# A change to a kernel

A Trainium2 kernel in raw Bass. Each change is traced through the code before it is run; then its result is given, and at the end why.

## The inputs

From the reference program:

~~~python
D_MODEL = 1024
BATCH = 1
SEQ = 256
DEPTH = 1
CTX_LEN = 256
GRID_W = 64
POOL_WINDOWS = (2, 4, 8, 16)
POOL_GROUPS = len(POOL_WINDOWS)
POOL_GROUP_DIM = 128
POOL_WIDTH = POOL_GROUPS * POOL_GROUP_DIM
GLA_HEADS = 4
GLA_DK = D_MODEL // 2
GLA_DV = D_MODEL
GLA_HK = GLA_DK // GLA_HEADS
GLA_HV = GLA_DV // GLA_HEADS
GLA_GATE_RANK = 16
GLA_GATE_NORMALIZER = 16.0
GLA_CHUNK = 64
N_BRANCHES = 2
IN_WIDTHS = (POOL_WIDTH, GLA_DK, GLA_DK, GLA_DV, GLA_DV, N_BRANCHES * D_MODEL, 2 * GLA_GATE_RANK)
IN_SPLITS = tuple(int(s) for s in np.cumsum(IN_WIDTHS)[:-1])
D_IN = int(sum(IN_WIDTHS))
N_GROUPS = 4
EXPERTS_PER_GROUP = 8
N_EXPERTS = N_GROUPS * EXPERTS_PER_GROUP
TOP_K_IN_GROUP = 2
D_EXPERT = D_MODEL // 2
MOD_CHUNKS = 6
EPS = 1e-6
DEPTH_2 = 2
HEAD_DIM = 64
N_MIXERS = 2
MOBA_HEADS = 16
MOBA_BLOCK = 256
MOBA_TOPK = 3
MOBA_Q_CHUNK = 32
DIL_GROUPS = ((128, 1), (512, 4), (2048, 16))
DIL_HEADS_PER_GROUP = 4
DIL_HEADS = DIL_HEADS_PER_GROUP * len(DIL_GROUPS)
def setup_inputs(seed=0):
    out = dict(first_inputs(seed))
    for name, value in second_inputs(seed + 1).items():
        if name != "x":
            out[name + "_2"] = value
    return out
def setup_inputs(seed=0):
    import zlib
    import numpy as np
    out = dict(_drawn_inputs(seed))
    spreads = {}
    factors = {'c_ctx': 3.33,
     'norm1_g': 3.456,
     'gla_a2_f': 3.613,
     'gla_a2_b': 3.747,
     'gla_onorm_g': 6.762,
     'pool_scale': 3.187,
     'router_grp_b': 64.0,
     'router_exp_b': 64.0,
     'norm2_g': 8.0}
    for name, (base, spread) in spreads.items():
        noise = np.random.default_rng([zlib.crc32(name.encode()), seed]).standard_normal(out[name].shape)
        drawn = base * np.exp(spread * noise) if base else spread * noise
        out[name] = jnp.asarray(drawn.astype(out[name].dtype))
    for name, factor in factors.items():
        out[name] = (out[name] * factor).astype(out[name].dtype)
    return out
~~~

## The kernel

This version passes the check below. Parts that the changes do not touch are left out, as marked.

~~~python
import numpy as np
import concourse.bass as bass
from concourse import mybir
from contextlib import ExitStack
P = 128
D = 1024
KT = D // P
T = 256
TT = T // P
CH = 64
NCH = T // CH
NH = 4
# ... lines 13 to 25 left out
ALPHA = 4.0 ** 0.25
# ... lines 27 to 31 left out
def constants():
# ... lines 33 to 35 left out
    parts = {
# ... lines 37 to 43 left out
    parts["cos"] = np.tile(np.cos(ang).astype(np.float32).T, (4, 1))
    parts["sin"] = np.tile(np.sin(ang).astype(np.float32).T, (4, 1))
# ... lines 46 to 74 left out
CONST_AT, _ = constants()
# ... lines 76 to 94 left out
MODS = (0, 2, 1, 3)
# ... lines 96 to 113 left out
def bank_plan():
# ... lines 115 to 144 left out
    for l in range(2):
        order += [("xT", (2 * l + 1, i), "V") for i in range(4)]
        order += [(f"ff{l}", (i, j), "V") for i in range(FF // 256) for j in range(2)]
# ... lines 148 to 161 left out
PARTS = {8: 2}
SLOT_OF, NTH, BEFORE, _held = [], [], [], {}
for _n, (_name, _s) in enumerate(SLABS):
    if _name == "moe":
        _slot = AHEAD_SLOTS[_s] if _s < AHEAD else SECOND_SLOTS.get(_s, TURN_SLOTS[_s % len(TURN_SLOTS)])
    elif _n < SLAB_AT["moe", 0]:
# ... lines 168 to 170 left out
    SLOT_OF.append(_slot)
    NTH.append(_held.get(_slot, (0, None))[0] + 1)
    BEFORE.append(_held.get(_slot, (0, None))[1])
# ... lines 174 to 187 left out
HALF_AT = {key: n for n, key in enumerate(HALVES)}
WB, FB = 2, 3
SUMMED = [h for h, (name, _, _) in enumerate(HALVES) if name == "w_o" or name[:-1] in ("proj", "ff_out")]
BUF_OF, PRIOR, _in = [], [], {}
for _h, (_name, _s, _u) in enumerate(HALVES):
    if _h < MIXER_HALVES:
        _buf = "m", {MIXER_HALVES - 2: WB, MIXER_HALVES - 1: 0}.get(_h, _h % WB)
    elif _name[:3] == "ff_":
        _buf = "w", (_h - HALF_AT[f"ff_in{_name[-1]}", 0, 0] + (2, 0)[int(_name[-1])]) % FB
    elif (_name, _s, _u) == ("proj1", 1, 0):
# ... lines 198 to 200 left out
    BUF_OF.append(_buf[1])
    PRIOR.append(_in.get(_buf))
    _in[_buf] = _h
BANK_AT = {(name, i): n for n, (name, i, _) in enumerate(_ORDER)}
OWNER = [o for _, _, o in _ORDER]
def build(nc, a, out):
# ... lines 207 to 213 left out
    with ctx:
        def sem(name):
            return ctx.enter_context(nc.semaphore(name))
        def sb(name, shape):
            return ctx.enter_context(nc.sbuf_tensor(name, shape, F32))
# ... lines 219 to 231 left out
        def at(o, *dims):
# ... lines 233 to 238 left out
            return v.rearrange(f"p ({names}) -> p {names}", **{f"x{i}": d for i, d in enumerate(dims)})
        def split_at(name, o, *dims):
            t = nc.alloc_sbuf_tensor_at(name, [P, int(np.prod(dims))], F32R, offset=arena_at + 4 * o)
            names = " ".join(f"x{i}" for i in range(len(dims)))
            return t[:, :].rearrange(f"p ({names}) -> p {names}", **{f"x{i}": d for i, d in enumerate(dims)})
# ... lines 244 to 305 left out
        xlo, xhi = xboth[:, 0, :, :], xboth[:, 1, :, :]
# ... lines 307 to 310 left out
        hres = at(20 * K1, TT, D)
        rsum_ = at(22 * K1, TT, D)
        ln_mix = at(38 * K1, 2, D)
        ln_mlp = at(40 * K1, 2, D)
# ... lines 315 to 358 left out
        lsum = sb("lsum", [P, TT, 2])
        nmean = sb("nmean", [P, TT])
# ... lines 361 to 374 left out
        over = sb("over", [P, TT, NE])
        n_over = sb("n_over", [P, 2])
        flag = ctx.enter_context(nc.sbuf_tensor("flag", [P, 1], mybir.dt.int32))
        nmax = sb("nmax", [P, TT, MOBA_H])
        ssum = sb("ssum", [P, TT, MOBA_H])
        share = sb("share", [P, TT, MOBA_H])
        least = sb("least", [P, TT, DIL_SLOTS])
        total = sb("total", [P, TT, DIL_SLOTS])
        RB = 4
        OPENED = 2
        ROUTER_BLOCKS = 3
        KEPT = {1: (0,), 2: (2,), 3: (2,), 4: (2,)}
        ring = ctx.enter_context(nc.psum_tensor("ring", [P, RB, 512], F32))
        acc = ctx.enter_context(nc.psum_tensor("acc", [P, TT, D], F32))
        consts_in = sem("consts_in")
        lr_in = sem("gate_rank_weights_in")
        pool_in = sem("pool_weights_in")
        router_in = sem("router_weights_in")
        ident_in = sem("identity_in")
        values_half_in = sem("first_half_of_third_value_slab_in")
# ... lines 395 to 415 left out
        ln_in = [sem("mix_norm_rows_in"), sem("mlp_norm_rows_in")]
        summed = sem("accumulated_half_done")
        acc_full = sem("token_tile_accumulated")
        column_done = sem("first_columns_of_second_tile_accumulated")
# ... lines 420 to 426 left out
        v_step = sem("vector_step")
        a_step = sem("scalar_step")
        names = "x1_ready part_ready part_high part_low bc_zero ones_ready tmp_ready base_ready ssq_ready lstd_ready centred_sum ht_ready hid_ready hlow_ready hsq_ready hhi_ready hlo_ready chi_ready clo_ready prehi_ready prelo_ready pre_used kT_done kc_done kT_ready ghi_ready glo_ready yhi_ready ylo_ready mlow_ready gated mixed zhi_ready zlo_ready abs_ready L_ready lr_ones whi_ready split_ready xhi_ready xlo_ready atthi_ready chosen_ready flag_ready pick_ready put_ready dcol_ready dsilu_scaled scol_zero scol_ready square_ready nstd_ready tn_ready mod_ready c_ready exp1_ready lr_part keys_ready cross_ready h_ready ez_ready ostd_ready on_ready z_ready lg_diff rexp_ready comb_ready ssq_half out_stored eps_ready ttok_ready gain_ready s1_ready hidT_ready put_done projected rope_read rot_ready value_ready scored masked max_ready exp_ready turned_done pT_ready weighted_done att_ready share_diff share_exp scaled_ready crossed_done attlo_ready".split()
        G = {n: sem(n) for n in names}
# ... lines 431 to 449 left out
        def finished(h):
# ... lines 451 to 461 left out
            return bank_full, BANK_AT[f"ff{l}", (i, 1)] + 1
        def half_of(h):
# ... lines 464 to 470 left out
            elif name == "pool_br":
# ... lines 472 to 477 left out
            elif BUF_OF[h] < WB:
# ... lines 479 to 497 left out
        def kT_bank(i):
            return acc[:, 0, 512 * i:512 * i + 512]
        def kc_bank(tt):
            return acc[:, 1, 512 * tt:512 * tt + 512]
# ... lines 502 to 522 left out
        def product_bank(i):
            return acc[:, 0, 512 * (i % 2):512 * (i % 2) + 512]
        def output_bank(l):
            return ring[:, 0, :] if l == 0 else acc[:, 1, 0:512]
        def cross_bank(l, g):
            return ring[:, 1 if l == 0 else 1 + g, :]
        def slab_freed(n):
# ... lines 530 to 536 left out
            if (name, s, 0) in HALF_AT:
                return G["split_ready"], max(h for h, (nm, s_, _) in enumerate(HALVES) if (nm, s_) == (name, s)) + 1
# ... lines 539 to 542 left out
            elif s in MODS:
# ... lines 544 to 573 left out
        def _(sp):
            def load(n, src):
                if BEFORE[n] is not None:
# ... lines 577 to 586 left out
            def load_expert(n, j, e):
# ... lines 588 to 594 left out
                elif SLOT_OF[n] in PARTS:
                    for i, part in enumerate(parted):
# ... lines 597 to 606 left out
            for (name, s), n in SLAB_AT.items():
# ... lines 608 to 614 left out
                if (name, s) == ("w_in", 1):
                    sp.wait_ge(G["bc_zero"], 4)
                    for j, dst in enumerate((bc_g1, bc_sh2, bc_gain2, bc_g2)):
# ... lines 618 to 671 left out
                elif name != "moe":
                    load(n, slab_source(name, s))
                    for l in range(2):
                        if n == SLAB_AT[f"qkv{l}", 0] + RING:
                            if l:
                                sp.wait_ge(G["ht_ready"], 4 * 4)
# ... lines 678 to 688 left out
                elif 3 <= s < looped or s >= looped + per * (TURNS - 3) and s != 3 * NE - 2:
# ... lines 690 to 703 left out
                    elif SLOT_OF[n] == 9:
                        sp.wait_ge(G["ht_ready"], 4)
# ... lines 706 to 735 left out
            for i in range(4):
                tt, q = divmod(i, 2)
                sp.wait_ge(G["ht_ready"], 4 * 5 + i + 1)
                f = slice(512 * q, 512 * q + 512)
                sp.dma_start(out[0][tt * P:(tt + 1) * P, f], hres[:, tt, f]).then_inc(G["out_stored"], 16)
# ... lines 741 to 751 left out
        def _(act):
            n_step = [0]
            def link(ins):
                n_step[0] += 1
                ins.then_inc(a_step, 1)
                act.wait_ge(a_step, n_step[0])
# ... lines 758 to 812 left out
            for n, (src, name) in enumerate(((ctok, "ctx"), (xtok, "x"))):
                act.wait_ge(tokens_in[name], 16)
                for tt in range(TT):
                    i = TT * n + tt
                    act.activation(squares[i], src[:, tt, :], ACT.Square, accum_out=nss[:, i:i + 1]).then_inc(G["square_ready"], 1)
# ... lines 818 to 870 left out
            for half in range(2):
                act.activation(ez[half], ez[half], ACT.Exp, scale=-1.0).then_inc(G["exp1_ready"], 1)
            pre_hi(3)
            for half in range(2):
                act.wait_ge(G["exp1_ready"], half + 1)
                act.activation(ez[half], ez[half], ACT.Ln, bias=1.0).then_inc(G["ez_ready"], 1)
# ... lines 877 to 985 left out
            def token_std(n, tt, src, dst, eps, bias=0.0):
                act.activation(dst, src, ACT.Square, bias=bias, accum_out=lss[:, tt:tt + 1]).then_inc(G["ssq_ready"], 1)
# ... lines 988 to 992 left out
            def residual_square(tt, q, n):
# ... lines 994 to 997 left out
                act.activation(at(44 * K1 + 512 * tt, 512), xres[:, tt, f], ACT.Square, accum_out=lsum[:, tt, q:q + 1]).then_inc(G["ssq_half"], 1)
            def residual_std(tt):
                act.wait_ge(G["ssq_half"], tt + 3)
                act.activation(lss[:, tt:tt + 1], lsum[:, tt, 0:1], ACT.Identity, bias=lsum[:, tt, 1:2]).then_inc(G["ssq_ready"], 1)
# ... lines 1002 to 1019 left out
            for tt in range(TT):
                act.wait_ge(G["ht_ready"], 2 * tt + 2)
# ... lines 1022 to 1058 left out
            def x_high(n, i):
                tt, q = divmod(i, 2)
                b = take("xT", (n, i)).rearrange("p (k t) -> p k t", k=4)
                act.activation(xhi[:, 4 * q:4 * q + 4, tt * P:(tt + 1) * P], b, ACT.Copy).then_inc(G["xhi_ready"], 1)
            def layer_std(n, tt):
                act.wait_ge(G["centred_sum"], TT * (n - 1) + tt + 1)
# ... lines 1065 to 1073 left out
            for l in range(2):
# ... lines 1075 to 1085 left out
                def exps(g, j):
# ... lines 1087 to 1089 left out
                    act.activation(sc[:, j, P:SC_W], sc[:, j, P:SC_W], ACT.Exp, bias=nmax[:, 1, h:h + 1],
                                   accum_out=ssum[:, 1, h:h + 1]).then_inc(G["exp_ready"], 1)
# ... lines 1092 to 1194 left out
        def _(dve):
            n_step = [0]
            def link(ins):
                n_step[0] += 1
                ins.then_inc(v_step, 1)
                dve.wait_ge(v_step, n_step[0])
# ... lines 1201 to 1203 left out
            def step(ins):
                ins.then_inc(v_step, 1)
                n_step[0] += 1
# ... lines 1207 to 1275 left out
            for q in range(2):
# ... lines 1277 to 1285 left out
                for kt in range(4 * q, 4 * q + 4):
                    dve.tensor_scalar(x_mod[:, kt, :], xT[:, kt, :], scale1[:, 0, kt:kt + 1], mod[:, kt, 0:1], ALU.mult, ALU.add).then_inc(G["h_ready"], 1)
# ... lines 1288 to 1316 left out
            for half in range(2):
                dve.wait_ge(G["ez_ready"], half + 1)
                for st in (2 * half, 2 * half + 1):
                    v = L[:, 2 * st:2 * st + 2, :]
                    dve.tensor_tensor(v, v, ez[half][:, 2 * (st % 2):2 * (st % 2) + 2, :], ALU.subtract).then_inc(G["L_ready"], 1)
# ... lines 1322 to 1363 left out
            dve.wait_ge(v_step, n_step[0])
# ... lines 1365 to 1391 left out
            for h in range(NH):
# ... lines 1393 to 1401 left out
                dve.wait_ge(v_step, n_step[0])
                for k in range(2):
                    dve.tensor_tensor(cross[:, h % 2, k, P * k:P * k + P], diagonal[:, 0, k, :], diagonal[:, 1, k, :], ALU.add).then_inc(G["cross_ready"], 1)
# ... lines 1405 to 1420 left out
            link(dve.reciprocal(orstd[:, :, :], orstd[:, :, :]))
# ... lines 1422 to 1426 left out
            def parts_added(name, i):
                c = pair_step(name, i)
                for j in range(2):
# ... lines 1430 to 1432 left out
                    dve.tensor_tensor(s, b[:, T:2 * T], s, ALU.add).then_inc(freed["V"], 1)
# ... lines 1434 to 1458 left out
            for i in range(8):
# ... lines 1460 to 1469 left out
                if i == 3:
                    dve.wait_ge(bc2_in, 16)
                    moved(dve, "mod_bc", 9)
                    link(dve.scalar_tensor_tensor(bc_gain2, bc_gain2, 1.0, bc_n2, ALU.add, ALU.mult))
                if i == 4:
                    on_diagonal = at(31 * K1, KT, P)
                    moved(dve, "mod_bc", 7)
                    link(dve.tensor_tensor(on_diagonal, bc_sh2.rearrange("p (k f) -> p k f", k=KT), ident.unsqueeze(1).to_broadcast([P, KT, P]), ALU.mult))
                    link(dve.tensor_reduce(shift2, on_diagonal, AX.X, ALU.add))
                if i == 5:
                    weighted_shift = at(31 * K1, KT, NG + NE)
                    dve.wait_ge(router_in, 16 * 4)
                    link(dve.tensor_tensor(weighted_shift, w_rt, shift2.unsqueeze(2).to_broadcast([P, KT, NG + NE]), ALU.mult))
                    link(dve.tensor_reduce(base, weighted_shift.rearrange("p k e -> p e k"), AX.X, ALU.add))
                    b_ = base[0:NG + NE, :]
                    dve.scalar_tensor_tensor(b_, ident[0:NG + NE, 0:NG + NE], rb[:, 0:1], b_, ALU.mult, ALU.add).then_inc(G["base_ready"], 1)
# ... lines 1486 to 1496 left out
            for i in range(4):
# ... lines 1498 to 1503 left out
                dve.tensor_tensor(z, z, v, ALU.add).then_inc(G["z_ready"], 1)
# ... lines 1505 to 1508 left out
            def rstd(n, tt):
                dve.wait_ge(G["lstd_ready"], TT * n + tt + 1)
                link(dve.reciprocal(lrstd[:, tt:tt + 1], lstd[:, tt:tt + 1]))
            def summed_tile(n, tt):
                if tt == 0:
                    dve.wait_ge(acc_full, n + 1)
                else:
                    last = ("w_o", 1, 1) if n == 0 else HALVES[HALF_AT[f"ff_in{n // 2}", 0, 0] - 1] if n % 2 else (f"ff_out{n // 2 - 1}", FF // 512 - 1, 1)
                    dve.wait_ge(*finished(HALF_AT[last]))
            half = [slice(512 * q, 512 * q + 512) for q in range(2)]
            moved(dve, "mod_bc", 11)
            dve.wait_ge(x_again, 16)
            def residual_of_mixer(tt, q):
                f = half[q]
                link(dve.tensor_tensor(tmp[:, tt, f], acc[:, tt, f], bc_g1[:, f], ALU.mult))
                dve.tensor_tensor(xres[:, tt, f], tmp[:, tt, f], xres[:, tt, f], ALU.add).then_inc(G["x1_ready"], 1)
            def gained(tt, q, n):
                dve.wait_ge(G["x1_ready"], n)
                dve.tensor_tensor(tmp[:, tt, half[q]], xres[:, tt, half[q]], bc_gain2[:, half[q]], ALU.mult).then_inc(G["tmp_ready"], 1)
            def normed(tt):
                rstd(0, tt)
                dve.wait_ge(G["tmp_ready"], tt + 3)
                for f in half:
                    dve.scalar_tensor_tensor(h2tok[:, tt, f], tmp[:, tt, f], lrstd[:, tt:tt + 1], bc_sh2[:, f], ALU.mult, ALU.add).then_inc(G["ht_ready"], 1)
# ... lines 1533 to 1537 left out
            summed_tile(0, 0)
            residual_of_mixer(0, 1)
            gained(0, 1, 3)
            summed_tile(0, 1)
# ... lines 1542 to 1547 left out
            for tt in range(TT):
                dve.scalar_tensor_tensor(b[:, tt, :], take("router", tt)[:, 0:NG + NE], lrstd[:, tt:tt + 1], base, ALU.mult, ALU.add).then_inc(freed["V"], 1)
# ... lines 1550 to 1558 left out
            step(dve.tensor_reduce(m1, lge, AX.X, ALU.max))
            link(dve.tensor_reduce(gm, lgg, AX.X, ALU.max))
            step(dve.tensor_tensor(eq, lge, of_groups(m1), ALU.is_equal))
            dve.tensor_tensor(gdiff, lgg, of_tiles(gm), ALU.subtract).then_inc(G["lg_diff"], 1)
            link(dve.tensor_tensor(geq, lgg, of_tiles(gm), ALU.is_equal))
            step(dve.tensor_tensor(key, eq, first8, ALU.mult))
            link(dve.tensor_tensor(gkey, geq, first4, ALU.mult))
            step(dve.tensor_reduce(km, key, AX.X, ALU.max))
            link(dve.tensor_reduce(gkm, gkey, AX.X, ALU.max))
            step(dve.tensor_tensor(one, first8, of_groups(km), ALU.is_equal))
            link(dve.tensor_tensor(grp, first4, of_tiles(gkm), ALU.is_equal))
            link(dve.scalar_tensor_tensor(next_, one, -3.0e38, lge, ALU.mult, ALU.add))
            link(dve.tensor_reduce(m2, next_, AX.X, ALU.max))
            link(dve.tensor_tensor(eq, next_, of_groups(m2), ALU.is_equal))
            link(dve.tensor_tensor(key, eq, first8, ALU.mult))
            link(dve.tensor_reduce(km, key, AX.X, ALU.max))
            link(dve.tensor_tensor(two, first8, of_groups(km), ALU.is_equal))
            link(dve.tensor_tensor(eq, one, two, ALU.add))
# ... lines 1577 to 1596 left out
            link(dve.tensor_reduce(gsum, gexp, AX.X, ALU.add))
            link(dve.scalar_tensor_tensor(w1_, drop, 1.0, of_tiles(gsum), ALU.add, ALU.mult))
            link(dve.reciprocal(w1_, w1_))
            link(dve.tensor_tensor(w2_, w1_, drop, ALU.mult))
            step(dve.tensor_tensor(one, one, of_groups(w1_), ALU.mult))
            link(dve.tensor_tensor(two, two, of_groups(w2_), ALU.mult))
            link(dve.tensor_tensor(one, one, two, ALU.add))
            dve.tensor_tensor(comb[:, :, 0:NE].rearrange(by_group, g=NG), one, of_groups(grp), ALU.mult).then_inc(G["comb_ready"], 1)
            dve.wait_ge(G["comb_ready"], 1)
            step(dve.scalar_tensor_tensor(over[:, :, :], pos[:, :, 0:NE], float(CAP), comb[:, :, 0:NE], ALU.is_gt, ALU.mult))
# ... lines 1607 to 1634 left out
            with dve.If(overflow > 0):
                dve.sem_inc(d_used, 1)
                with dve.Fori(0, NE) as e:
# ... lines 1638 to 1640 left out
                    for i, part in enumerate(parted):
# ... lines 1642 to 1655 left out
            def x_low(n, i):
# ... lines 1657 to 1659 left out
                v = xhi[:, 4 * q:4 * q + 4, tt * P:(tt + 1) * P].bitcast(F32)
                dve.tensor_tensor(xlo[:, 4 * q:4 * q + 4, tt * P:(tt + 1) * P], b, v, ALU.subtract).then_inc(freed["V"], 1)
            dve.wait_ge(fin_in, 16)
            for tt in range(TT):
                rstd(1, tt)
                for f in half:
                    dve.scalar_tensor_tensor(hres[:, tt, f], acc[:, tt, f], lrstd[:, tt:tt + 1], fin_g[:, f], ALU.mult, ALU.mult).then_inc(G["ht_ready"], 1)
            split_lo(MIXER_HALVES)
            for i in range(4):
# ... lines 1669 to 1703 stand in the diff
                    for i in range(4):
                        x_low(n, i)
            for l in range(2):
                h0 = HALF_AT[f"qkv{l}", 0, 0]
                ct, st = (C(n).unsqueeze(1).to_broadcast([P, 2, T]) for n in ("cos", "sin"))
                def rotary(i):
# ... lines 1710 to 1722 left out
                    dve.tensor_tensor(dst[:, 1, :], by_cos[:, 1, :], by_sin[:, 0, :], ALU.add).then_inc(G["rot_ready"], 1)
                def masked(g, j):
# ... lines 1725 to 1728 left out
                    dve.tensor_tensor(sc[:, j, :], ring[:, j, 0:SC_W], masks[:, g if l else 0, :], ALU.add).then_inc(G["masked"], 1)
# ... lines 1730 to 1747 left out
                def normalised(g):
                    f = share[:, :, GROUP * g:GROUP * g + GROUP]
                    dve.wait_ge(G["exp_ready"], heads_before(l, g) + GROUP)
                    link(dve.reciprocal(f, ssum[:, :, GROUP * g:GROUP * g + GROUP]))
# ... lines 1752 to 1759 left out
                if l == 0:
                    for i, (kind, g) in enumerate(PRODUCTS[0]):
# ... lines 1762 to 1778 left out
                else:
# ... lines 1780 to 1804 left out
                    link(dve.tensor_reduce(least[:, :, :], n12.rearrange(by_slot, g=3), AX.X, ALU.min))
# ... lines 1806 to 1808 left out
                    link(dve.tensor_tensor(s12, s12, f12, ALU.mult))
                    link(dve.tensor_reduce(total[:, :, :], s12.rearrange(by_slot, g=3), AX.X, ALU.add))
                    link(dve.reciprocal(total[:, :, :], total[:, :, :]))
                    link(dve.tensor_tensor(grouped(f12), grouped(f12), over_groups(total[:, :, :]), ALU.mult))
# ... lines 1813 to 1823 left out
                layer_norm(2 * l + 1, ln_mix, (ln_in[0], 32 * (l + 1)))
                for i in range(FB):
                    split_lo(hf + i)
                for i in range(NFF):
                    c = NFF * l + i
                    s, v = hsum[:, i % 2, :, :], hsq[:, i % 2, :, :]
                    for j in range(2):
                        b = take(f"ff{l}", (i, j))
                        dve.wait_ge(G["hlow_ready"], 2 * c + j + 1)
                        dve.tensor_tensor(s[:, j, :], b[:, T:2 * T], s[:, j, :], ALU.add).then_inc(freed["V"], 1)
                    moved(dve, f"ff{l}", (i, 1))
                    if c >= 2:
                        dve.wait_ge(G["hid_ready"], 2 * c - 2)
                    dve.scalar_tensor_tensor(v, s, 0.0, s, ALU.max, ALU.mult).then_inc(G["hsq_ready"], 1)
                    dve.wait_ge(G["hid_ready"], 2 * c + 1)
                    dve.tensor_tensor(hidlo[:, i % HB, :, :], v, hidhi[:, i % HB, :, :].bitcast(F32), ALU.subtract).then_inc(G["hid_ready"], 1)
# ... lines 1840 to 1849 stand in the diff
            def bank(name, i):
                g = BANK_AT[name, i]
                if g >= RB:
                    pe.wait_ge(*freed_by(g - RB))
                return bank_of(name, i)
            def arrive(name, s, k, w):
                n = SLAB_AT[name, s]
# ... lines 1857 to 1862 left out
            def turn(name, i, src, tt, q):
                b = bank(name, i)
# ... lines 1865 to 1888 left out
            def paired(name, i, h, both, m0=0):
                wh, wl = weights(h)
                ks = wh.shape[1]
                for j in range(2):
                    b = bank(name, (i, j))
                    m = slice((m0 + j) * P, (m0 + j + 1) * P)
                    for kt in range(ks):
                        pe.matmul(b.rearrange("p (s t) -> p s t", s=2), wh[:, kt, m], both[:, :, kt, :], start=(kt == 0), stop=False,
# ... lines 1897 to 1899 left out
            def pair_half(banks, h):
                wh, wl = weights(h)
                for j, b in enumerate(banks):
                    m = slice(j * P, (j + 1) * P)
                    for kt in range(KT):
                        pe.matmul(b.rearrange("p (s t) -> p s t", s=2), wh[:, kt, m], xboth[:, :, kt, :], start=(kt == 0), stop=False,
                                  skip_group_check=True)
                        ins = pe.matmul(b[:, T:2 * T], wl[:, kt, m], xhi[:, kt, :], start=False, stop=(kt == KT - 1), skip_group_check=True)
                    full(ins)
            def first_half(bank_part, h, n, done):
                _, wh, wl = half_of(h)
                pe.wait_ge(G["whi_ready"], h + 1)
                passes = ((wh, xhi), (wl, xhi), (wh, xlo)) if n == 0 else ((wh, xhi), (wh, xlo), (wl, xhi))
# ... lines 1913 to 1926 stand in the diff
                                            stop=last, skip_group_check=True)
                            if last:
                                done(j, ins)
            pe.wait_ge(ident_in, 16)
            pe.wait_ge(rows_in, 16 * len(VEC_ROWS))
            b = bank("vectors", 0)
            full(pe.transpose(b[:, 0:NVEC], rows[0:NVEC, :], ident[0:NVEC, 0:NVEC]))
            for n, (name, src) in enumerate((("c_tiles", ctok), ("x_tiles", xtok))):
# ... lines 1935 to 1937 left out
            def mod_rows(s):
                if s == 0:
                    pe.wait_ge(G["scol_ready"], 1)
                parts = {MODS[1]: scale_half_in, MODS[-1]: mod_half_in}
                b = bank("mod_rows", s)
                if s in parts:
                    pe.wait_ge(parts[s], 16)
# ... lines 1945 to 1947 left out
                for half in range(2):
                    if s == MODS[1] and half:
                        kept_busy(acc[:, 1, 512:], 2, P)
                        mod_cols(MODS[0])
                    if s in parts and half:
                        arrive("mod", s, KT, 512)
                    for g in range(4):
                        kt = 4 * half + g
                        ins = pe.matmul(b[32 * g:32 * g + 32, :], scol[:, kt, :], w[:, kt, :], start=(half == 0), stop=(half == 1))
                full(ins)
            def mod_cols(s):
                moved(pe, "mod_rows", s)
                b = bank("mod_cols", s)
# ... lines 1961 to 1963 left out
            def mod_bc(s):
                b = bank("mod_bc", s)
                if s == 4:
                    pe.wait_ge(G["ones_ready"], 1)
                pe.wait_ge(G["part_high"], s - 3)
                pe.matmul(b, ones_r[:, :], mod_high, start=True, stop=False)
                pe.wait_ge(G["part_low"], s - 3)
                full(pe.matmul(b, ones_r[:, :], mod_low[s % 2], start=False, stop=True))
            def t_columns(h, hi, lo, tt):
                wh, wl = weights(h)
                ks = wh.shape[1]
                t_ = slice(tt * P, (tt + 1) * P)
                for f in range(0, D, 512):
                    o, c = acc[:, tt, f:f + 512], slice(f, f + 512)
                    for k in range(ks):
                        pe.matmul(o, hi[:, k, t_], wh[:, k, c], start=False, stop=False, skip_group_check=True)
                        pe.matmul(o, hi[:, k, t_], wl[:, k, c], start=False, stop=False, skip_group_check=True)
                        ins = pe.matmul(o, lo[:, k, t_], wh[:, k, c], start=False, stop=(k == ks - 1), skip_group_check=True)
                    if f == 0:
                        ins.then_inc(column_done, 1)
                return ins
            def t_half(h, hi, lo, k0, first, last, f0, tiles=(0, 1), ready=None):
                wh, wl = weights(h)
                ks, w = wh.shape[1], wh.shape[2]
                for tt in tiles:
                    t_ = slice(tt * P, (tt + 1) * P)
                    for k in range(ks):
                        if ready and tt == 0:
                            ready(k0 + k)
                        for j in range(w // 512):
                            o, c = acc[:, tt, f0 + 512 * j:f0 + 512 * j + 512], slice(512 * j, 512 * j + 512)
                            pe.matmul(o, hi[:, k0 + k, t_], wh[:, k, c], start=(first and k == 0), stop=False, skip_group_check=True)
                            pe.matmul(o, hi[:, k0 + k, t_], wl[:, k, c], start=False, stop=False, skip_group_check=True)
                            ins = pe.matmul(o, lo[:, k0 + k, t_], wh[:, k, c], start=False, stop=(last and k == ks - 1), skip_group_check=True)
# ... lines 1998 to 2005 left out
            def turned_tokens(n, src, name="xT"):
                for i in range(4):
                    tt, q = divmod(i, 2)
                    b = bank(name, (n - 1, i) if name == "xT" else i)
                    if i in KEPT[n]:
                        kept_busy(b, 2 if n == 1 else 3)
                    pe.wait_ge(G["ht_ready"], 4 * n + i + 1)
# ... lines 2013 to 2015 left out
            def keys_x(u, passes, i):
                _, wh, wl = pre_half(u)
                for p_ in passes:
                    w, x = ((wh, hhi), (wl, hhi), (wh, hlo))[p_]
# ... lines 2020 to 2028 left out
            def t_pre(o, i, hi, lo, tt, blocks=range(KT // 2)):
                u = PRE[i][2]
                _, wh, wl = pre_half(i)
                t_ = slice(tt * P, (tt + 1) * P)
                for k in blocks:
                    kt = KT // 2 * u + k
                    pe.matmul(o, hi[:, kt, t_], wh[:, k, :], start=(kt == 0), stop=False, skip_group_check=True)
                    pe.matmul(o, hi[:, kt, t_], wl[:, k, :], start=False, stop=False, skip_group_check=True)
                    ins = pe.matmul(o, lo[:, kt, t_], wh[:, k, :], start=False, stop=(kt == KT - 1), skip_group_check=True)
# ... lines 2038 to 2040 left out
            kept_busy(acc[:, 1, 512:], 2, P)
            mod_cols(MODS[1])
            kept_busy(acc[:, 1, 512:], 6, P)
# ... lines 2044 to 2056 left out
            b = bank("lr", 0)
# ... lines 2058 to 2065 left out
            def gates_of(tt):
                moved(pe, "lr", 0)
                for j in range(4):
                    p_ = slice(32 * j, 32 * j + RANK + 1)
                    full(pe.matmul(bank("z", (tt, j)), lrT[p_, tt * P:(tt + 1) * P], a2[p_, :], start=True, stop=True))
# ... lines 2071 to 2080 left out
            def pre_tokens(i0, banks, hi, lo, last=True):
                for u in range(2):
                    pe.wait_ge(G["prelo_ready"], i0 + u + 1)
                    for tt, b in enumerate(banks):
# ... lines 2085 to 2089 left out
            pre_tokens(2, [bank("v", i) for i in (0, 1)], hhi, hlo, last=False)
            pe.wait_ge(consts_in, 16)
            for i in range(4):
                d, hp = divmod(i, 2)
                pe.wait_ge(G["L_ready"], d + 1)
                b = bank("cum", i)
# ... lines 2096 to 2102 left out
            for i in range(4):
                d, tt = divmod(i, 2)
                b = bank("remc", i)
# ... lines 2106 to 2111 left out
            pre_tokens(2, [bank("v", i) for i in (2, 3)], chi, clo)
            mod_bc(5)
            banks = [bank("qT", i) for i in range(2)]
            for u in range(2):
                pe.wait_ge(G["prelo_ready"], 4 + u + 1)
                _, wh, wl = pre_half(4 + u)
                for i, b in enumerate(banks):
                    for k in range(KT // 2):
                        kt = KT // 2 * u + k
                        for j in range(2):
                            m = slice((2 * i + j) * P, (2 * i + j + 1) * P)
                            ins = three(b[:, j * T:(j + 1) * T], wh[:, k, m], wl[:, k, m], hhi[:, kt, :], hlo[:, kt, :],
# ... lines 2124 to 2128 left out
            pre_tokens(6, [bank("v", i) for i in (4, 5)], hhi, hlo, last=False)
            mod_bc(6)
            pre_tokens(6, [bank("v", i) for i in (6, 7)], chi, clo)
            mod_bc(7)
            moved(pe, "v", 7)
            def states(h):
                hk, hv = slice(h * P, (h + 1) * P), slice(h * HV, (h + 1) * HV)
                b = bank("s0", h)
# ... lines 2137 to 2140 left out
            def crossings(h):
                for d in range(2):
                    b = bank("sT", (h, d))
# ... lines 2144 to 2153 left out
            def read_out(h):
# ... lines 2155 to 2157 left out
                b = bank("o", h)
# ... lines 2159 to 2176 left out
            pre_tokens(8, [bank("u", i) for i in range(2)], hhi, hlo)
# ... lines 2178 to 2180 left out
            for i in range(2):
                b = bank("pool", i)
# ... lines 2183 to 2191 left out
            for i in range(2):
                b = bank("y1", i)
# ... lines 2194 to 2204 left out
            b = bank("base", 0)
# ... lines 2206 to 2221 left out
            def opened(tt):
                for f in range(0, D, 512):
                    ins = pe.matmul(acc[:, tt, f:f + 512], ident, xres[:, tt, f:f + 512], start=True, stop=False, skip_group_check=True)
# ... lines 2225 to 2259 left out
            def experts(it, first, last=False, static=True):
# ... lines 2261 to 2283 left out
                def down_slab(j):
# ... lines 2285 to 2290 left out
                    parts = parted if at_slot in PARTS else [slot[at_slot]]
# ... lines 2292 to 2303 left out
                for j in range(EXPERTS_PER_TURN):
# ... lines 2305 to 2359 left out
                    for i in range(2):
                        if not first or j or i:
                            pe.wait_ge(G["put_done"], it * 8 * EXPERTS_PER_TURN + (8 * j + 4 * i))
                        for g in range(4):
                            tt, p_ = (g + i) % 2, slice(32 * g, 32 * g + 32)
                            pe.matmul(acc[:, tt, D // 4 * g:D // 4 * (g + 1)], putT[p_, j, tt * P:(tt + 1) * P], ys[p_, :],
# ... lines 2366 to 2371 left out
            with pe.If(pe.value_load(flag[0:1, 0:1]) > 0):
# ... lines 2373 to 2379 left out
                with pe.Fori(0, NE) as e:
# ... lines 2381 to 2393 left out
                    for kt in range(4):
                        for tt in range(TT):
                            for f in range(0, D, 512):
                                ins = pe.matmul(acc[:, tt, f:f + 512], dhid[:, kt, tt * P:(tt + 1) * P], w2[kt][:, f:f + 512], start=False,
# ... lines 2398 to 2403 left out
            turned_tokens(1, hres)
            for l in range(2):
                h0 = HALF_AT[f"qkv{l}", 0, 0]
                def project(i, kt):
# ... lines 2408 to 2419 left out
                    wh, wl = weights(h0 + i) if kt == 0 else half_of(h0 + i)[1:]
                    b = product_bank(i)
                    for j in range(2):
                        o, first, last = b[:, j * T:(j + 1) * T], kt == 0 and j == 0, kt == KT - 1
                        if kind == "v":
                            t_ = slice(j * P, (j + 1) * P)
                            pe.matmul(o, xhi[:, kt, t_], wh[:, kt, :], start=first, stop=False, skip_group_check=True)
                            pe.matmul(o, xhi[:, kt, t_], wl[:, kt, :], start=False, stop=False, skip_group_check=True)
                            ins = pe.matmul(o, xlo[:, kt, t_], wh[:, kt, :], start=False, stop=last, skip_group_check=True)
                        else:
                            m = slice(j * P, (j + 1) * P)
                            ins = three(o, wh[:, kt, m], wl[:, kt, m], xhi[:, kt, :], xlo[:, kt, :], first, last)
                    if kt == KT - 1:
                        ins.then_inc(G["projected"], 1)
                def scores(g):
# ... lines 2435 to 2440 left out
                    for tt, keys in ((0, P), (1, T)):
                        o = slice(P * tt, P * tt + keys)
                        for half in range(2):
                            for j in range(GROUP):
                                p_ = slice(32 * j, 32 * j + 32)
                                ins = pe.matmul(ring[:, j, o], rot[p_, 0, half, tt * P:(tt + 1) * P], rot[p_, 1, half, 0:keys],
                                                start=(half == 0), stop=(half == 1))
                                if tt and half:
# ... lines 2449 to 2476 left out
                def proj_step(g, tt, k):
                    if tt == 0 and k == 0:
                        pe.wait_ge(G["attlo_ready"], groups_before(l, g) + 1)
                    wh, wl = weights(h1_ + g) if tt == 0 and k == 0 else half_of(h1_ + g)[1:]
                    t_ = slice(tt * P, (tt + 1) * P)
                    hi, lo = atthi[:, 2 * g + k, t_], attlo[:, 2 * g + k, t_]
                    for q in range(2):
                        o, c = acc[:, tt, 512 * q:512 * q + 512], slice(512 * q, 512 * q + 512)
                        pe.matmul(o, hi, wh[:, k, c], start=(g == 0 and k == 0), stop=False, skip_group_check=True)
                        pe.matmul(o, hi, wl[:, k, c], start=False, stop=False, skip_group_check=True)
                        ins = pe.matmul(o, lo, wh[:, k, c], start=False, stop=(g == GROUPS[l] - 1 and k == 1), skip_group_check=True)
# ... lines 2488 to 2491 left out
                def proj_passes(g, tt):
                    _, wh, wl = half_of(h1_ + g)
# ... lines 2494 to 2496 left out
                    for n, (rows_, w) in enumerate(((atthi, wh), (atthi, wl), (attlo, wh))):
# ... lines 2498 to 2501 left out
                        for k in range(2):
                            for q in range(2):
                                c = slice(512 * q, 512 * q + 512)
                                ins = pe.matmul(acc[:, tt, c], rows_[:, 2 * g + k, t_], w[:, k, c], start=False, stop=(n == 2 and k == 1),
# ... lines 2506 to 2510 left out
                if l == 0:
                    for i, (kind, g) in enumerate(PRODUCTS[0]):
# ... lines 2513 to 2540 left out
                else:
                    for i, (kind, g) in enumerate(PRODUCTS[1]):
# ... lines 2543 to 2567 left out
                    for k in range(2):
                        proj_step(0, 0, k)
                    crossed(2)
                    for g, tt in ((0, 1), (1, 0), (2, 0), (1, 1)):
                        for k in range(2):
                            proj_step(g, tt, k)
                    proj_last(2)
# ... lines 2575 to 2589 stand in the diff
                hidden_in(0)
                for i in range(1, NFF):
                    hidden_in(i)
                    if i < NFF - 1:
                        hidden_out(i - 1).then_inc(summed, 1)
                hidden_out(NFF - 2, (0,))
                hidden_out(NFF - 1, (0,))
# ... lines 2597 to 2599 left out
                if l == 0:
                    turned_tokens(3, hres)
# ... lines 2602 to 2618 left out
~~~

## The check

Each version is built for the chip and then run in the instruction-level simulator with its race detector on. The run must end, and the outputs must be finite and agree with the reference within bounds. A version can fail by a data race, a semaphore race, a deadlock, NaN or inf, wrong values, a read of memory that it has not written, or a refusal by the build. The simulator fills memory that was never written with NaN and refuses most reads of bytes that still belong to an earlier tile. The race detector takes semaphore waits and drains, with what follows from them, as order. Queue order serves between TensorE's matmuls and transposes, except in the row-tile case below; on another engine it does not order a compute instruction's write after an earlier compute instruction's read, whatever the distance. It also counts as data races, when nothing orders them, two engines on one PSUM bank and 32-partition quadrant, reads included; two matmuls from different row tiles of one tiling mode into one bank and quadrant; and two Pool instructions in which different Q7 cores both read or both write the same 16 partitions, the cores being counted from each operand's start partition. A wait on an engine's compute instruction covers its earlier compute instructions. Most reads of SBUF or PSUM bytes last written under another tensor's name are refused, padding included.

## Change 1, to the kernel above

~~~diff
--- before.py
+++ after.py
@@ -1669,35 +1669,33 @@
                 x_low(0, i)
             split_lo(MIXER_HALVES + 1)
             def layer_norm(n, rows_, landing):
-                def first_residual():
-                    summed_tile(n, 0)
-                    step(dve.scalar_tensor_tensor(rsum_[:, 0, :], hres[:, 0, :], ALPHA, acc[:, 0, :], ALU.mult, ALU.add, accum_out=lsum[:, 0, 0:1]))
+                def residual(tt):
+                    if tt == 0:
+                        summed_tile(n, 0)
+                    for q, f in enumerate(half):
+                        if tt == 1 and q == 0:
+                            dve.wait_ge(column_done, n)
+                        elif tt == 1:
+                            summed_tile(n, 1)
+                        step(dve.scalar_tensor_tensor(rsum_[:, tt, f], hres[:, tt, f], ALPHA, acc[:, tt, f], ALU.mult, ALU.add,
+                                                      accum_out=lsum[:, tt, q:q + 1]))
                     dve.wait_ge(v_step, n_step[0])
-                    dve.tensor_scalar(nmean[:, 0:1], lsum[:, 0, 0:1], -1.0 / D, None, ALU.mult).then_inc(G["centred_sum"], 1)
-                def second_residual():
-                    for q, f in enumerate(half):
-                        if q == 0:
-                            dve.wait_ge(column_done, n)
-                        else:
-                            summed_tile(n, 1)
-                        step(dve.scalar_tensor_tensor(rsum_[:, 1, f], hres[:, 1, f], ALPHA, acc[:, 1, f], ALU.mult, ALU.add, accum_out=lsum[:, 1, q:q + 1]))
-                    dve.wait_ge(v_step, n_step[0])
-                    dve.tensor_scalar(nmean[:, 1:2], lsum[:, 1, 0:1], lsum[:, 1, 1:2], -1.0 / D, ALU.add, ALU.mult).then_inc(G["centred_sum"], 1)
-                parts = [(slice(0, D),), half]
+                    dve.tensor_scalar(nmean[:, tt:tt + 1], lsum[:, tt, 0:1], lsum[:, tt, 1:2], -1.0 / D, ALU.add,
+                                      ALU.mult).then_inc(G["centred_sum"], 1)
                 def scaled(tt):
                     dve.wait_ge(G["centred_sum"], TT * (n - 1) + tt + 1)
-                    for f in parts[tt]:
+                    for f in half:
                         step(dve.scalar_tensor_tensor(hres[:, tt, f], rsum_[:, tt, f], nmean[:, tt:tt + 1], rows_[:, 0, f], ALU.add, ALU.mult))
                 def shifted(tt):
                     rstd(n + 1, tt)
-                    for f in parts[tt]:
+                    for f in half:
                         dve.scalar_tensor_tensor(hres[:, tt, f], hres[:, tt, f], lrstd[:, tt:tt + 1], rows_[:, 1, f], ALU.mult,
-                                                 ALU.add).then_inc(G["ht_ready"], 2 // len(parts[tt]))
-                first_residual()
+                                                 ALU.add).then_inc(G["ht_ready"], 1)
+                residual(0)
                 dve.wait_ge(*landing)
                 scaled(0)
                 shifted(0)
-                second_residual()
+                residual(1)
                 scaled(1)
                 shifted(1)
                 if n < 4:
@@ -1840,10 +1838,9 @@
                     for j in (2 * i + 2, 2 * i + 3):
                         if FB <= j < 2 * NFF:
                             split_lo(hf + j)
+                layer_norm(2 * l + 2, ln_mlp, (ln_in[1], 32 * (l + 1)))
                 if l == 0:
                     split_lo(HALF_AT["qkv1", 0, 0])
-                layer_norm(2 * l + 2, ln_mlp, (ln_in[1], 32 * (l + 1)))
-                if l == 0:
                     split_lo(HALF_AT["qkv1", 0, 0] + 1)
         @block.tensor
         def _(pe):
@@ -1913,14 +1910,12 @@
                 for w, x in passes:
                     if w is wl:
                         pe.wait_ge(G["split_ready"], h + 1)
-                    by_columns = n % 2 and w is wh and x is xhi
-                    steps = [(kt, (j,)) for j in range(2) for kt in range(KT)] if by_columns else [(kt, (0, 1)) for kt in range(KT)]
-                    for kt, columns in steps:
+                    for kt in range(KT):
                         if kt % 4 == 0 and x is xlo:
                             moved(pe, "xT", (n, 2 + kt // 4))
                         elif kt % 4 == 0 and w is wh and x is xhi:
                             pe.wait_ge(G["xhi_ready"], 4 * n + 2 + kt // 4 + 1)
-                        for j in columns:
+                        for j in range(2):
                             o, opens = bank_part(j, x is xlo)
                             last = (w, x) == passes[-1] and kt == KT - 1
                             ins = pe.matmul(o, w[:, kt, j * P:(j + 1) * P], x[:, kt, :], start=(w is wh and x is xhi and kt == 0 and opens),
@@ -2575,15 +2570,13 @@
                 turned_tokens(2 * l + 2, hres)
                 def hidden_in(i):
                     h = HALF_AT[f"ff_in{l}", i // 2, i % 2]
+                    banks = [bank(f"ff{l}", (i, j)) for j in range(2)]
                     if i == 0:
-                        banks = []
                         def bank_part(j, low):
-                            if j == len(banks):
-                                banks.append(bank(f"ff{l}", (0, j)))
                             return banks[j][:, 0:T] if low else banks[j][:, T:2 * T], True
                         first_half(bank_part, h, 2 * l + 1, lambda j, ins: full(ins))
                     else:
-                        pair_half([bank(f"ff{l}", (i, j)) for j in range(2)], h)
+                        pair_half(banks, h)
                 def hidden_out(i, tiles=(0, 1)):
                     pe.wait_ge(G["hid_ready"], 2 * (NFF * l + i) + 2)
                     return t_half(HALF_AT[f"ff_out{l}", i // 2, i % 2], hidhi[:, i % HB], hidlo[:, i % HB], 0, i == 0, i == NFF - 1, 0, tiles)
~~~

### Trace

1. Hunks in diff order.
 - `layer_norm`, residual: tile 0 goes from one 1024-wide instruction to two 512-wide ones. Touches `rsum_`, `hres`, `acc`, `lsum[:, 0, 0:2]`, `nmean`, `v_step`, `centred_sum`.
 - `scaled`, `shifted`: both tiles in halves; `ht_ready` rises by 1 per half.
 - End of the FF loop on Vector: `split_lo` of the first qkv1 half moves behind `layer_norm(2)`.
 - `first_half`: `by_columns` goes; for odd n the first pass runs kt outer, j inner.
 - `hidden_in`: both `ff{l}` banks are taken before the first pass.

2. Residual, tile 0. `summed_tile(n, 0)` waits `acc_full >= n + 1`, the same wait as the removed `first_residual`. Then q=0 reads `acc[:, 0, 0:512]` and q=1 reads `acc[:, 0, 512:1024]`. Each has one PSUM input and writes SBUF, which is legal for Vector. Tile 1 keeps `column_done >= n` before q=0 and `summed_tile(n, 1)` before q=1, so no wait is lost.

3. Is `lsum[:, 0, 1:2]` a new write that could meet an old reader? Scalar's `residual_square` wrote it and `residual_std` reads it as `bias=lsum[:, tt, 1:2]`, with an increment of `ssq_ready`; that sum leads to `lstd`. Vector's `rstd(0, 0)` waits `lstd_ready >= 1` in `normed(0)`, long before `layer_norm(1)`. From one norm to the next, the reader is the `nmean` instruction. It increments `centred_sum`, and `scaled` on the same engine waits `TT * (n - 1) + tt + 1`: 1 and 2 for n=1, 7 and 8 for n=4. The read is therefore ordered before the next write.

4. Is `nmean` read from settled sums? The Trainium skill's VectorE page warns that a same-engine read after write needs a semaphore. Both halves go through `step`, which raises `v_step` and `n_step` by one each, and `dve.wait_ge(v_step, n_step[0])` stands before the `tensor_scalar`. The extra step is counted on both sides. The arithmetic `(l0 + l1) * (-1/D)` is the form that tile 1 already had, with one pointer scalar and one immediate. This closes.

5. Does `scaled(0)` overwrite `hres[:, 0, :]` before the residual has read it? The `v_step` wait covers both halves, so no. `shifted` reads what `scaled` wrote: `rstd` ends in `link`, whose wait includes the two `step`s of `scaled`. `rsum_` is also read by Scalar for the variance. Its next rewrite lies behind `rstd(n + 1, tt)`, which waits on `lstd_ready`.

6. `ht_ready` arithmetic. `normed` gives 4 and the final MoE norm 4 more, total 8. Before, `layer_norm` gave 2 from tile 0 in one increment plus 1+1, so 4. Now it is 1+1+1+1, also 4. Totals after n=1..4 are 12, 16, 20 and 24.
 - Tensor in `turned_tokens(2)` waits 9, 10, 11, 12 for i=0..3. At 9 only columns 0:512 of tile 0 are done. Does it read only that half? `tt, q = divmod(i, 2)` numbers the blocks by half, and `x_high` consumes block i as kt `4*q..4*q+4`. Tile 1 already signalled per half under the same numbering.
 - The SP store waits 21..24 with `f = slice(512 * q, 512 * q + 512)`, matching one half each.
 - SP's wait on 16 is reached only after every half of `layer_norm(2)`.
 All increments come from one engine, and the threshold meanings agree.

7. Does a later Tensor write into `acc[:, 0, ...]` rely on the old single read? `turned_tokens` waits `ht_ready >= 4n + 1` before the next phase's products. That increment follows `scaled(0)`, which follows the wait on both residual halves. Tile 1 is covered by waits 4n+3 and 4n+4. While Vector reads tile 0's two banks, Tensor may write tile 1, which is in other banks. No bank conflict arises.

8. Moved `split_lo`. Could `layer_norm(2)` now wait on something that needs it? Its waits include:
 - `summed_tile(2, 0)`: `acc_full >= 3`.
 - `summed_tile(2, 1)`: `finished` of `("ff_out0", FF // 512 - 1, 1)`.
 - Landing: `ln_in[1] >= 32`.
 - `lstd_ready`, then `x_low(2, i)` on the xT blocks.
 The ff_out0 splits are done before or inside the loop, which runs `split_lo(hf + j)` up to `2 * NFF`. Tensor issues `turned_tokens(3, hres)` before l=1 starts, so the first `project` with its split wait comes after the four blocks of transposes.

9. SP side of the same move. `slab_freed` returns `split_ready` for split slabs, so a load into qkv1's slot waits on `split_ready`. Is the mlp row load behind it? For l=0 the rows are loaded at `SLAB_AT["qkv0", 0] + RING`, much earlier. The l=1 rows come at qkv1 + RING and already wait `ht_ready >= 16`, the end of `layer_norm(2)`. No cycle shows.
 Scalar's weight-splitting order is left out. A wait of Scalar on this low split before `layer_std(2)` is not seen. The two splits stay in the order half 0, half 1, so thresholds `h + 1` keep their meaning.

10. `first_half` with n=1. Passes are (wh, xhi), (wh, xlo), (wl, xhi). In the first, kt=0 waits `xhi_ready >= 4 + 2 + 0 + 1 = 7`, and kt=4 waits 8: the tile 1 blocks. For kt=0, j=0 and j=1 open their two different banks with `start`; kt=1..7 accumulate.
 Does the second start clear the first group's bits? By the Trainium skill's PSUM page a first matmul clears only its own bank over the quadrants written, and j=1 is another bank. Pass two writes `banks[j][:, 0:T]` with start false; those bits were cleared at kt=0, so it overwrites at kt=0 and then adds. `last` falls in pass three at kt=7, with `done(0)` then `done(1)`, as before, because that pass was never by columns. The sum per output uses the same kt order.

11. Bank taking. `ff{l} (0, 0)` and `(0, 1)` follow four `xT` entries in the order list, so with RB=4 they wait for `xT (2l+1, 0)` and `(2l+1, 1)` to be freed by Vector's `x_low`. Does `x_low` need the FF product? No: it takes xT blocks from `turned_tokens`, which Tensor issued earlier in full. Taking bank `(0, 1)` sooner only delays Tensor. For i > 0, `pair_half(banks, h)` receives the same two banks in the same order. `half` in the Vector block is the pair of slices set before `residual_of_mixer`; the removed code used that same name for tile 1.

12. Weighing. Every change coarsens overlap or splits an instruction, with counters that still sum to 4 per norm. The riskiest new access is the second-half read of `acc[:, 0, 512:]` with its write to `lsum[:, 0, 1:2]`, closed by `dve.wait_ge(v_step, n_step[0])`. The remaining uncertainty is Scalar's left-out order around the delayed split. The forecast is a pass.

Verdict before the run: it passes the check (chance of passing: 92 in 100).

### Result

The version passed the check. It also gave the right result on a Trainium2 chip.

## Why change 1 passed

A near version failed with a data race:

~~~text
PsumBankConflict: PSUM bank conflict (core 0): DVE READ(acc) and the earlier PE WRITE(acc) both use PSUM bank 7, partitions 0-31, and nothing orders them: the earlier instruction is PE instruction #4427 and engine DVE is only synchronized with PE instructions through #4421.
Prior Instruction I-8728 :  PE Matmult out=[dt.float32@acc_set+1792:[[2048, 128], [1, 256]]] in=[dt.float32r@whi_53_set+1792:[[4096, 128], [1, 256]], dt.float32r@attlo_58_set+1920:[[2048, 128], [1, 128]]] start_tensor_calc=False stop_tensor_calc=True tile_size=(128, 128) tile_position=(0, 0)  update:S[accumulated_half_done]++1
[cut]
~~~

From that version to this one (the hunks that bear on the fault; one other is left out):

~~~diff
--- before.py
+++ after.py
@@ -383,5 +383,4 @@
         RB = 4
         OPENED = 2
-        LAST_COLUMNS = slice(0, 512), slice(512, 768), slice(768, 1024)
         ROUTER_BLOCKS = 3
         KEPT = {1: (0,), 2: (2,), 3: (2,), 4: (2,)}
@@ -1671,39 +1670,31 @@
             split_lo(MIXER_HALVES + 1)
             def layer_norm(n, rows_, landing):
-                def first_residual():
-                    summed_tile(n, 0)
+                def residual(tt):
+                    if tt == 0:
+                        summed_tile(n, 0)
                     for q, f in enumerate(half):
-                        step(dve.scalar_tensor_tensor(rsum_[:, 0, f], hres[:, 0, f], ALPHA, acc[:, 0, f], ALU.mult, ALU.add, accum_out=lsum[:, 0, q:q + 1]))
+                        if tt == 1 and q == 0:
+                            dve.wait_ge(column_done, n)
+                        elif tt == 1:
+                            summed_tile(n, 1)
+                        step(dve.scalar_tensor_tensor(rsum_[:, tt, f], hres[:, tt, f], ALPHA, acc[:, tt, f], ALU.mult, ALU.add,
+                                                      accum_out=lsum[:, tt, q:q + 1]))
                     dve.wait_ge(v_step, n_step[0])
-                    dve.tensor_scalar(nmean[:, 0:1], lsum[:, 0, 0:1], lsum[:, 0, 1:2], -1.0 / D, ALU.add, ALU.mult).then_inc(G["centred_sum"], 1)
-                def second_residual():
-                    for i, f in enumerate(LAST_COLUMNS):
-                        if i < 2:
-                            dve.wait_ge(column_done, 2 * (n - 1) + i + 1)
-                        else:
-                            link(dve.tensor_tensor(lsum[:, 0, 0:1], lsum[:, 1, 0:1], lsum[:, 1, 1:2], ALU.add))
-                            summed_tile(n, 1)
-                        ins = dve.scalar_tensor_tensor(rsum_[:, 1, f], hres[:, 1, f], ALPHA, acc[:, 1, f], ALU.mult, ALU.add, accum_out=lsum[:, 1, min(i, 1):min(i, 1) + 1])
-                        if i == 1:
-                            link(ins)
-                        else:
-                            step(ins)
-                    dve.wait_ge(v_step, n_step[0])
-                    dve.tensor_scalar(nmean[:, 1:2], lsum[:, 0, 0:1], lsum[:, 1, 1:2], -1.0 / D, ALU.add, ALU.mult).then_inc(G["centred_sum"], 1)
-                parts = half, half
+                    dve.tensor_scalar(nmean[:, tt:tt + 1], lsum[:, tt, 0:1], lsum[:, tt, 1:2], -1.0 / D, ALU.add,
+                                      ALU.mult).then_inc(G["centred_sum"], 1)
                 def scaled(tt):
                     dve.wait_ge(G["centred_sum"], TT * (n - 1) + tt + 1)
-                    for f in parts[tt]:
+                    for f in half:
                         step(dve.scalar_tensor_tensor(hres[:, tt, f], rsum_[:, tt, f], nmean[:, tt:tt + 1], rows_[:, 0, f], ALU.add, ALU.mult))
                 def shifted(tt):
                     rstd(n + 1, tt)
-                    for f in parts[tt]:
+                    for f in half:
                         dve.scalar_tensor_tensor(hres[:, tt, f], hres[:, tt, f], lrstd[:, tt:tt + 1], rows_[:, 1, f], ALU.mult,
-                                                 ALU.add).then_inc(G["ht_ready"], 2 // len(parts[tt]))
-                first_residual()
+                                                 ALU.add).then_inc(G["ht_ready"], 1)
+                residual(0)
                 dve.wait_ge(*landing)
                 scaled(0)
                 shifted(0)
-                second_residual()
+                residual(1)
                 scaled(1)
                 shifted(1)
@@ -1979,11 +1969,11 @@
                 ks = wh.shape[1]
                 t_ = slice(tt * P, (tt + 1) * P)
-                for i, c in enumerate(LAST_COLUMNS):
-                    o = acc[:, tt, c]
+                for f in range(0, D, 512):
+                    o, c = acc[:, tt, f:f + 512], slice(f, f + 512)
                     for k in range(ks):
                         pe.matmul(o, hi[:, k, t_], wh[:, k, c], start=False, stop=False, skip_group_check=True)
                         pe.matmul(o, hi[:, k, t_], wl[:, k, c], start=False, stop=False, skip_group_check=True)
                         ins = pe.matmul(o, lo[:, k, t_], wh[:, k, c], start=False, stop=(k == ks - 1), skip_group_check=True)
-                    if i < 2:
+                    if f == 0:
                         ins.then_inc(column_done, 1)
                 return ins
~~~

The tightest place is tile 1. `residual(1)` reads `acc[:, 1, 0:512]` after only `dve.wait_ge(column_done, n)`, while TensorE still writes `acc[:, 1, 512:1024]`. That is safe because `for f in range(0, D, 512)` in `t_columns` cuts the columns at a 2 KiB bank edge, and `summed_tile(n, 1)` stands before the read of the second bank.

The near version cut at `slice(512, 768), slice(768, 1024)`, both in one bank, and raised `column_done` after each of its first two pieces. Vector could therefore read columns 512 to 767 while TensorE wrote 768 to 1023 beside them. The message fits: bank 7, a 256-wide PE write at `acc_set+1792` (1024 + 768), and Vector synchronized only through #4421. From there to #4427 is six matmuls, two k steps of three, which is the last piece. The Vector read is the `i == 1` residual, the one read of that bank that waits only for the second `column_done`; the printed part of the message gives no id for it.

The deciding rule is in the message and in the Trainium skill's PSUM page: two engines may not be on one bank and quadrant at once, even at different columns. Splitting tile 0 adds no such exposure, since `summed_tile(n, 0)` precedes both of its halves.

The trace in hindsight. Step 2 decided it: tile 1 keeps `column_done >= n` before its first half and `summed_tile(n, 1)` before its second. It did not say that these halves are whole banks, which is the point the near version broke; step 12 ranked the tile 0 read as riskiest instead. Steps 4 and 6 correctly closed the settled sums and the count of 4 per norm. Step 5's Scalar read of `rsum_` rests on left-out lines, and step 9 left Scalar's order around the delayed split open. The pass settles that doubt in the simulator, and the reported chip run gave the right result.

To carry over. When an accumulated PSUM tile is read in pieces while TensorE still writes the rest, check that each early-signalled piece ends on a 2 KiB bank edge; disjoint columns of one bank still conflict.
